# RG-LRU stage: order and gating of the sync engine's loads and stores in the channel-tile loop

A Trainium2 kernel in raw Bass, reviewed for correctness before it was run.

## The reference

~~~python
import math
import jax
import jax.numpy as jnp
from jax import lax
import numpy as np
D_MODEL = 1024
BATCH = 1
SEQ = 128
DEPTH = 1
DEC_BATCH = 1
DEC_SEQ = 2048
PAST_LEN = 128
GRID_W = 64
D_MIX = D_MODEL
D_RNN = D_MIX // 2
D_HY = D_MIX - D_RNN
N_RNN_HEADS = 8
RNN_HEAD_DIM = D_RNN // N_RNN_HEADS
RG_CONV_W = 4
RG_C = 8.0
HY_CONV_W = 3
HY_ORDER = 2
HY_BANDS = 16
HY_EMB = 1 + 2 * HY_BANDS
HY_FH = 64
HY_DECAY_TARGET = 1e-2
HY_DECAY_PCT_SHORT = 0.3
HY_DECAY_PCT_LONG = 1.5
D_FF = ((8 * D_MODEL // 3 + 127) // 128) * 128
FFN_CONV_W = 3
D_IN = 2 * D_RNN + 3 * D_HY
N_MOD = 6
EPS = 1e-6
kernel_name = 'hymba_rglru_hyena_prefix_dit_step'
def rms_norm(x, g):
    x32 = x.astype(jnp.float32)
    y = x32 * lax.rsqrt(jnp.mean(x32 * x32, axis=-1, keepdims=True) + EPS)
    return y.astype(x.dtype) * g
def dwconv1d(x, w, b):
    K = w.shape[0]
    L = x.shape[1]
    left = K // 2
    xp = jnp.pad(x, ((0, 0), (left, K - 1 - left), (0, 0)))
    out = xp[:, 0:L] * w[0]
    for k in range(1, K):
        out = out + xp[:, k:k + L] * w[k]
    return out + b
def dwconv2d_grid(x, w, b):
    B, L, C = x.shape
    rows = L // GRID_W
    xg = x.reshape(B, rows, GRID_W, C)
    y = lax.conv_general_dilated(xg, w[:, :, None, :], window_strides=(1, 1), padding='SAME',
                                 dimension_numbers=('NHWC', 'HWIO', 'NHWC'), feature_group_count=C)
    return y.reshape(B, L, C) + b
def _lin_combine(e1, e2):
    a1, b1 = e1
    a2, b2 = e2
    return a1 * a2, a2 * b1 + b2
def rglru(x, h0, gate_w, gate_b, a_param, reverse):
    B, L, _ = x.shape
    x32 = x.astype(jnp.float32)
    xh = x32.reshape(B, L, N_RNN_HEADS, RNN_HEAD_DIM)
    g = jnp.einsum('blhi,ghij->gblhj', xh, gate_w.astype(jnp.float32)).reshape(2, B, L, D_RNN)
    g = g + gate_b.astype(jnp.float32)[:, None, None, :]
    r = jax.nn.sigmoid(g[0])
    i = jax.nn.sigmoid(g[1])
    log_a = -RG_C * r * jax.nn.softplus(-a_param.astype(jnp.float32))
    a = jnp.exp(log_a)
    b = x32 * i * jnp.sqrt(-jnp.expm1(2.0 * log_a))
    A, Bc = lax.associative_scan(_lin_combine, (a, b), reverse=reverse, axis=1)
    return A * h0.astype(jnp.float32)[:, None, :] + Bc
def hyena_filter_fft(L, w1, b1, w2, b2, w3, freq):
    f32 = jnp.float32
    pos = jnp.arange(L, dtype=f32)
    t = pos / max(L - 1, 1)
    omega = 2.0 * math.pi * pos / L
    bands = jnp.linspace(1e-4, HY_BANDS - 1, HY_BANDS, dtype=f32)
    ang = omega[:, None] * bands[None, :]
    feats = jnp.concatenate([t[:, None], jnp.cos(ang), jnp.sin(ang)], axis=-1)
    fr = freq.astype(f32)
    h = jnp.sin(fr[0] * (feats @ w1.astype(f32) + b1.astype(f32)))
    h = jnp.sin(fr[1] * (h @ w2.astype(f32) + b2.astype(f32)))
    h = (h @ w3.astype(f32)).reshape(L, HY_ORDER, 2, D_HY)
    min_decay = math.log(HY_DECAY_TARGET) / HY_DECAY_PCT_LONG
    max_decay = math.log(HY_DECAY_TARGET) / HY_DECAY_PCT_SHORT
    deltas = jnp.abs(jnp.linspace(min_decay, max_decay, D_HY, dtype=f32))
    h = h * jnp.exp(-t[:, None] * deltas[None, :])[:, None, None, :]
    h_fwd = h[:, :, 0]
    h_bwd = h[:, :, 1]
    circ = jnp.concatenate([h_fwd, jnp.zeros((1, HY_ORDER, D_HY), f32), h_bwd[:0:-1]], axis=0)
    return jnp.fft.rfft(circ, axis=0)
def fft_long_conv(u, k_f, bias):
    L = u.shape[1]
    U = jnp.fft.rfft(u, n=2 * L, axis=1)
    y = jnp.fft.irfft(U * k_f[None], n=2 * L, axis=1)[:, :L]
    return y + u * bias.astype(jnp.float32)
def trunk_layer(x, mod, h0_f, h0_b, p, on_grid):
    shift1, scale1, gate1, shift2, scale2, gate2 = jnp.split(mod[:, None, :], N_MOD, axis=-1)
    xn = rms_norm(x, p['g_norm1']) * (1 + scale1) + shift1
    proj = xn @ p['w_in']
    x_r = proj[..., :D_RNN]
    y_r = proj[..., D_RNN:2 * D_RNN]
    hy_in = proj[..., 2 * D_RNN:]
    xc = dwconv1d(x_r, p['rg_conv_w'], p['rg_conv_b'])
    h_f = rglru(xc, h0_f, p['rg_gate_w'][0], p['rg_gate_b'][0], p['rg_a'][0], False)
    h_b = rglru(xc, h0_b, p['rg_gate_w'][1], p['rg_gate_b'][1], p['rg_a'][1], True)
    o_r = ((h_f + h_b) * jax.nn.gelu(y_r.astype(jnp.float32))).astype(x.dtype)
    hy = dwconv1d(hy_in, p['hy_conv_w'], p['hy_conv_b']).astype(jnp.float32)
    v, x1, x2 = jnp.split(hy, 3, axis=-1)
    k_f = hyena_filter_fft(x.shape[1], p['hf_w1'], p['hf_b1'], p['hf_w2'], p['hf_b2'], p['hf_w3'], p['hf_freq'])
    z = x1 * fft_long_conv(v, k_f[:, 0], p['hy_bias'][0])
    z = x2 * fft_long_conv(z, k_f[:, 1], p['hy_bias'][1])
    o_h = z.astype(x.dtype)
    o = jnp.concatenate([rms_norm(o_r, p['g_rnn_out']), rms_norm(o_h, p['g_hy_out'])], axis=-1) @ p['w_out']
    x = x + gate1 * o
    xn2 = rms_norm(x, p['g_norm2']) * (1 + scale2) + shift2
    a_ff, g_ff = jnp.split(xn2 @ p['w_up'], 2, axis=-1)
    if on_grid:
        g_ff = dwconv2d_grid(g_ff, p['ffn_conv_w'], p['ffn_conv_b'])
    else:
        g_ff = dwconv1d(g_ff, p['ffn_conv_w'][1], p['ffn_conv_b'])
    x = x + gate2 * ((jax.nn.gelu(g_ff) * a_ff) @ p['w_down'])
    return x, h_f[:, -1], h_b[:, 0]
def setup_inputs(seed: int = 0) -> dict:
    key = jax.random.key(seed)
    ks = iter(jax.random.split(key, 48))
    def nrm(shape, scale):
        return scale * jax.random.normal(next(ks), shape, jnp.float32)
    x_prompt = nrm((BATCH, SEQ, D_MODEL), 1.0)
    x_sample = nrm((DEC_BATCH, DEC_SEQ, D_MODEL), 1.0)
    state_rglru = nrm((DEC_BATCH, DEPTH, 2, D_RNN), 0.5)
    c = nrm((DEC_BATCH, D_MODEL), 1.0)
    c_ctx = nrm((D_MODEL,), 1.0)
    w_ada = nrm((DEPTH, D_MODEL, N_MOD * D_MODEL), 0.5 * D_MODEL ** -0.5)
    b_ada = nrm((DEPTH, N_MOD * D_MODEL), 0.02)
    g_norm1 = 1.0 + nrm((DEPTH, D_MODEL), 0.02)
    g_norm2 = 1.0 + nrm((DEPTH, D_MODEL), 0.02)
    w_in = nrm((DEPTH, D_MODEL, D_IN), D_MODEL ** -0.5)
    rg_conv_w = nrm((DEPTH, RG_CONV_W, D_RNN), RG_CONV_W ** -0.5)
    rg_conv_b = nrm((DEPTH, D_RNN), 0.02)
    rg_gate_w = nrm((DEPTH, 2, 2, N_RNN_HEADS, RNN_HEAD_DIM, RNN_HEAD_DIM), RNN_HEAD_DIM ** -0.5)
    rg_gate_b = nrm((DEPTH, 2, 2, D_RNN), 0.02)
    u = jax.random.uniform(next(ks), (DEPTH, 2, D_RNN), jnp.float32, 0.9, 0.999)
    a_base = u ** (1.0 / RG_C)
    rg_a = jnp.log(a_base) - jnp.log1p(-a_base)
    hy_conv_w = nrm((DEPTH, HY_CONV_W, 3 * D_HY), HY_CONV_W ** -0.5)
    hy_conv_b = nrm((DEPTH, 3 * D_HY), 0.02)
    hf_w1 = nrm((DEPTH, HY_EMB, HY_FH), HY_EMB ** -0.5)
    hf_b1 = nrm((DEPTH, HY_FH), 0.1)
    hf_w2 = nrm((DEPTH, HY_FH, HY_FH), HY_FH ** -0.5)
    hf_b2 = nrm((DEPTH, HY_FH), 0.1)
    hf_w3 = nrm((DEPTH, HY_FH, HY_ORDER * 2 * D_HY), HY_FH ** -0.5)
    hf_freq = 1.0 + nrm((DEPTH, 2, HY_FH), 0.1)
    hy_bias = nrm((DEPTH, HY_ORDER, D_HY), 0.5)
    g_rnn_out = 1.0 + nrm((DEPTH, D_RNN), 0.02)
    g_hy_out = 1.0 + nrm((DEPTH, D_HY), 0.02)
    w_out = nrm((DEPTH, D_MIX, D_MODEL), D_MIX ** -0.5)
    w_up = nrm((DEPTH, D_MODEL, 2 * D_FF), D_MODEL ** -0.5)
    ffn_conv_w = nrm((DEPTH, FFN_CONV_W, FFN_CONV_W, D_FF), 1.0 / FFN_CONV_W)
    ffn_conv_b = nrm((DEPTH, D_FF), 0.02)
    w_down = nrm((DEPTH, D_FF, D_MODEL), D_FF ** -0.5)
    g_final = 1.0 + nrm((D_MODEL,), 0.02)
    return {'x_prompt': x_prompt, 'x_sample': x_sample, 'state_rglru': state_rglru, 'c': c, 'c_ctx': c_ctx,
            'w_ada': w_ada, 'b_ada': b_ada, 'g_norm1': g_norm1, 'g_norm2': g_norm2, 'w_in': w_in,
            'rg_conv_w': rg_conv_w, 'rg_conv_b': rg_conv_b, 'rg_gate_w': rg_gate_w, 'rg_gate_b': rg_gate_b,
            'rg_a': rg_a, 'hy_conv_w': hy_conv_w, 'hy_conv_b': hy_conv_b, 'hf_w1': hf_w1, 'hf_b1': hf_b1,
            'hf_w2': hf_w2, 'hf_b2': hf_b2, 'hf_w3': hf_w3, 'hf_freq': hf_freq, 'hy_bias': hy_bias,
            'g_rnn_out': g_rnn_out, 'g_hy_out': g_hy_out, 'w_out': w_out, 'w_up': w_up,
            'ffn_conv_w': ffn_conv_w, 'ffn_conv_b': ffn_conv_b, 'w_down': w_down, 'g_final': g_final}
def reference(x_prompt, x_sample, state_rglru, c, c_ctx, w_ada, b_ada, g_norm1, g_norm2, w_in,
              rg_conv_w, rg_conv_b, rg_gate_w, rg_gate_b, rg_a, hy_conv_w, hy_conv_b, hf_w1, hf_b1,
              hf_w2, hf_b2, hf_w3, hf_freq, hy_bias, g_rnn_out, g_hy_out, w_out, w_up,
              ffn_conv_w, ffn_conv_b, w_down, g_final):
    xp = x_prompt
    xs = x_sample
    zero_h = jnp.zeros((x_prompt.shape[0], D_RNN), jnp.float32)
    new_states = []
    for l in range(DEPTH):
        p = {'g_norm1': g_norm1[l], 'g_norm2': g_norm2[l], 'w_in': w_in[l],
             'rg_conv_w': rg_conv_w[l], 'rg_conv_b': rg_conv_b[l], 'rg_gate_w': rg_gate_w[l],
             'rg_gate_b': rg_gate_b[l], 'rg_a': rg_a[l], 'hy_conv_w': hy_conv_w[l], 'hy_conv_b': hy_conv_b[l],
             'hf_w1': hf_w1[l], 'hf_b1': hf_b1[l], 'hf_w2': hf_w2[l], 'hf_b2': hf_b2[l], 'hf_w3': hf_w3[l],
             'hf_freq': hf_freq[l], 'hy_bias': hy_bias[l], 'g_rnn_out': g_rnn_out[l], 'g_hy_out': g_hy_out[l],
             'w_out': w_out[l], 'w_up': w_up[l], 'ffn_conv_w': ffn_conv_w[l], 'ffn_conv_b': ffn_conv_b[l],
             'w_down': w_down[l]}
        mod_ctx = jax.nn.silu(c_ctx)[None, :] @ w_ada[l] + b_ada[l]
        mod_lat = jax.nn.silu(c) @ w_ada[l] + b_ada[l]
        xp, hf_last, hb_first = trunk_layer(xp, mod_ctx, zero_h, zero_h, p, False)
        new_states.append(jnp.stack([hf_last, hb_first], axis=1).astype(x_prompt.dtype))
        xs, _, _ = trunk_layer(xs, mod_lat, state_rglru[:, l, 0], state_rglru[:, l, 1], p, True)
    y_prompt = rms_norm(xp, g_final)
    y_sample = rms_norm(xs, g_final)
    new_state_rglru = jnp.stack(new_states, axis=1)
    return (y_prompt, y_sample, new_state_rglru)
_drawn_inputs = setup_inputs
def setup_inputs(seed=0):
    import zlib
    import numpy as np
    out = dict(_drawn_inputs(seed))
    spreads = {}
    factors = {'state_rglru': 6.789,
     'g_norm1': 5.988,
     'g_norm2': 8.0,
     'rg_gate_b': 16.941,
     'g_rnn_out': 27.318,
     'g_hy_out': 24.629,
     'ffn_conv_b': 8.0,
     'g_final': 8.033,
     'rg_conv_b': 2.984}
    for name, (base, spread) in spreads.items():
        noise = np.random.default_rng([zlib.crc32(name.encode()), seed]).standard_normal(out[name].shape)
        drawn = base * np.exp(spread * noise) if base else spread * noise
        out[name] = jnp.asarray(drawn.astype(out[name].dtype))
    for name, factor in factors.items():
        out[name] = (out[name] * factor).astype(out[name].dtype)
    return out
~~~

## The kernel before

This version passed the check below.

Parts that the change does not touch are left out, as marked.

~~~python
import math
from contextlib import ExitStack
import numpy as np
import concourse.bass as bass
from concourse import mybir
from concourse.alu_op_type import AluOpType as ALU
F32 = mybir.dt.float32
F32R = mybir.dt.float32r
ACT = mybir.ActivationFunctionType
P = 128
D_MODEL = 1024
KM = D_MODEL // P
SEQ_LAT, SEQ_CTX = 2048, 128
T = SEQ_LAT + SEQ_CTX
GRID_W = 64
GRID_H = SEQ_LAT // GRID_W
D_RNN = D_HY = 512
CT = D_RNN // P
D_FF = 2816
KF = D_FF // P
HY_BANDS = 16
N_MOD = 6
EPS = 1e-6
RG_C = 8.0
N_CONV = 4 * CT
N_IN = 5 * CT
TOKEN_BLOCKS = [(0, 448), (448, 448), (896, 448), (1344, 448), (1792, 384)]
NB = len(TOKEN_BLOCKS)
CTX_AT = SEQ_LAT
POS_LAT, POS_CTX = 2 * SEQ_LAT, 2 * SEQ_CTX
POS = POS_LAT + POS_CTX
POS_BLOCKS = [(s, min(512, POS - s)) for s in range(0, POS, 512)]
ROW_TILES = POS // P
PARAMS = {}
# ... lines 35 to 38 left out
N_PARAMS = sum(w for _, w in PARAMS.values())
SHIFT1, SCALE1, GATE1, SHIFT2, SCALE2, GATE2 = (KM * j for j in range(N_MOD))
LAT, CTX = 0, 1
PAD_AT_LAT, PAD_AT_CTX = 2, 2 + SEQ_LAT + 3
PAD_LEN = PAD_AT_CTX + SEQ_CTX + 1
# ... lines 44 to 54 left out
NORM_BLOCKS = [(s, min(256, T - s)) for s in range(0, T, 256)]
NNB = len(NORM_BLOCKS)
SCALED_SLOTS = 4
# ... lines 58 to 61 left out
def norm_buffers(sb, norm_sems, tag, groups, sum_bank, rstd_banks, lent):
# ... lines 63 to 65 left out
    for name in starts:
        starts[name] += (16 * len(NORM_BLOCKS[int(name[-1])::3]) if name.startswith("x_loaded")
                         else NNB * (3 if groups == 1 else 2) if name == "folded"
                         else NNB if name in ("summed", "mean_ready", "inverse_ready", "root_ready", "rstd_ready") else KM * NNB)
# ... lines 70 to 84 left out
def norm_load(sp, nb, source, b):
# ... lines 86 to 88 left out
    sp.dma_start(nb["x"][b % 3][:, :, :w], source.rearrange("k p t -> p k t")[:, :, s:s + w])\
      .then_inc(nb["sems"][f"x_loaded{b % 3}"], 16)
def norm_scalar(nc, act, nb, shift, xh):
    def square(b, k):
        if k == 0:
            norm_wait(act, nb, f"x_loaded{b % 3}", 16 * (b // 3 + 1))
            if b:
                norm_wait(act, nb, "summed", b)
# ... lines 97 to 252 left out
def modulation(nc, sem, d, keep):
# ... lines 254 to 260 left out
    with ExitStack() as ctx:
        def sb(name, shape, dt=F32):
            return ctx.enter_context(nc.sbuf_tensor(name, shape, dt))
# ... lines 264 to 273 left out
        ps = ctx.enter_context(nc.psum_tensor("mod_psum", [2, 2, 512], F32))
        turned = ctx.enter_context(nc.psum_tensor("mod_turned", [P, N_MOD * KM, 2], F32))
        ps_mlp = ctx.enter_context(nc.psum_tensor("mlp_psum", [P, 4, 512], F32))
# ... lines 277 to 369 left out
                    nc.vector.scalar_tensor_tensor(out=x, in0=k, scalar=-two_pi_lo, in1=x,
                                                   op0=ALU.mult, op1=ALU.add).then_inc(turns_done, 1)
                    dve.wait_ge(turns_done, n + 1)
                    nc.vector.tensor_scalar(x, x, pi_below, -pi_below, ALU.min, ALU.max).then_inc(angle_ready, 1)
                n = 0
                for c in range(chunks):
                    dve.wait_ge(chunk_done, c + 1)
                    at = c * width
                    nc.vector.tensor_tensor(rows[:, at:at + width], ps[:, c % 2, :], bias[:, at:at + width],
                                            ALU.add).then_inc(row_done, 1)
                    for layer, b in mlp_order[c]:
                        reduce_angle(n, layer, b)
                        n += 1
                dve.wait_ge(turn_done, 1)
                own.done(nc.vector.tensor_copy(mod[:], turned[:]))
                own.wait()
                for scale, at, g in ((scale1, SCALE1, "g1"), (scale2, SCALE2, "g2")):
                    g0, gw = PARAMS[g]
                    gain = params[:, g0:g0 + gw].unsqueeze(2).broadcast_to([P, KM, 2])
                    own.done(nc.vector.scalar_tensor_tensor(out=scale[:], in0=mod[:, at:at + KM, :], scalar=1.0,
                                                            in1=gain, op0=ALU.add, op1=ALU.mult))
            @block.gpsimd
            def _(pool):
                nc.gpsimd.memset(w1[:], 0.0).then_inc(mlp_zeroed, 1)
                nc.gpsimd.memset(w2[:], 0.0).then_inc(mlp_zeroed, 1)
                nc.gpsimd.memset(ones[:], 1.0).then_inc(ones_done, 1)
                nc.gpsimd.memset(keep["zero"][:], 0.0).then_inc(ones_done, 1)
                pool.wait_ge(ones_done, 2)
            @block.tensor
            def _(pe):
                pe.wait_ge(silu_done, 1)
                n = 0
                for c in range(chunks):
                    for layer, b in mlp_order[c]:
                        s, w = POS_BLOCKS[b]
                        if n == 0:
                            pe.wait_ge(mlp_loaded, 32)
                            pe.wait_ge(feats_loaded, 16)
                        if layer == 1:
                            pe.wait_ge(sine_done, flat.index((0, b)) + 1)
                        if n >= 4:
                            pe.wait_ge(angle_step, (n - 4) * (sine_steps - 1) + 1)
                        pe.matmul(ps_mlp[:, n % 4, :w], (w2 if layer else w1)[:], feats[:, s:s + w],
                                  start=True, stop=True).then_inc(mlp_mm, 1)
                        n += 1
                    pe.wait_ge(w_loaded[c % 3], c // 3 * 16 + 16)
                    if c >= 2:
                        pe.wait_ge(row_done, c - 1)
                    for k in range(KM):
                        last = pe.matmul(ps[:, c % 2, :], act_c[:, k, :], wada[:, c % 3, k, :],
                                         start=(k == 0), stop=(k == KM - 1))
                    last.then_inc(chunk_done, 1)
                pe.wait_ge(row_done, chunks)
                for j in range(N_MOD * KM):
                    last = pe.transpose(turned[:, j, :], rows[:, j * P:(j + 1) * P], ident[0:2, 0:2])
                last.then_inc(turn_done, 1)
def in_proj(nc, sem, d, keep):
    with ExitStack() as ctx:
        def sb(name, shape, dt=F32):
            return ctx.enter_context(nc.sbuf_tensor(name, shape, dt))
        def psum(name, shape, dt=F32):
            return ctx.enter_context(nc.psum_tensor(name, shape, dt))
        xh, xl = sb("xh", [P, KM, T], F32R), sb("xl", [P, KM, T], F32R)
        padded = sb("padded", [P, PAD_LEN])
        norm_banks, banks = psum("in_norm_banks", [P, 3, 512]), psum("in_banks", [P, NB, 512])
        nb = norm_buffers(sb, keep["norm_sems"], "in", 1, norm_banks[:, 0], [norm_banks[:, 1], norm_banks[:, 2]],
                          padded)
        wb = weight_buffers(sb, sem, keep["zero"], "in")
        result = sb("in_result", [P, T])
        bank_free, pads_zero, tap_done, result_ready, result_stored = (sem(x) for x in (
            "in_bank_free", "in_pads_zero", "in_tap_done", "in_result_ready", "in_result_stored"))
        params, ones = keep["params"], keep["ones"]
        shift = keep["mod"][:, SHIFT1:SHIFT1 + KM, :]
        cw0, cb0 = PARAMS["cw"][0], PARAMS["cb"][0]
        with nc.Block() as block:
            @block.sync
            def _(sp):
                norm_load(sp, nb, d["xT"], 0)
                sp.dma_start(wb["whole"][:], d["w_in"][0]).then_inc(wb["loaded"], 16)
                norm_load(sp, nb, d["xT"], 1)
                sp.wait_ge(wb["ready"], 1)
                sp.dma_start(wb["whole"][:], d["w_in"][1]).then_inc(wb["loaded"], 16)
                for b in range(2, NNB):
                    norm_load(sp, nb, d["xT"], b)
                with sp.Fori(2, N_IN) as n:
                    sp.wait_ge(wb["ready"], n)
                    sp.dma_start(wb["whole"][:], d["w_in"][n]).then_inc(wb["loaded"], 16)
                    sp.wait_ge(result_ready, n - 1)
                    sp.dma_start(d["pre"][n - 2], result[:]).then_inc(result_stored, 16)
                for n in range(N_IN - 2, N_IN):
                    sp.wait_ge(result_ready, n + 1)
                    sp.dma_start(d["pre"][n], result[:]).then_inc(result_stored, 16)
                sp.wait_ge(result_stored, 16 * (N_IN + 1))
            @block.scalar
            def _(act):
                norm_scalar(nc, act, nb, shift, xh)
                act.wait_ge(pads_zero, 1)
                with act.Fori(0, N_CONV) as n:
                    for b, (s, w) in enumerate(TOKEN_BLOCKS):
                        act.wait_ge(wb["block_done"], n * NB + b + 1)
                        for at, width, m in segments(s, w):
                            to = at + (PAD_AT_LAT if m == LAT else PAD_AT_CTX - CTX_AT)
                            last = nc.scalar.activation(padded[:, to:to + width], banks[:, b, at - s:at - s + width],
                                                        ACT.Copy)
                        last.then_inc(bank_free, 1)
                    act.wait_ge(result_ready, n + 1)
                with act.Fori(N_CONV, N_IN) as n:
                    act.wait_ge(result_stored, n * 16 + 16)
                    for b, (s, w) in enumerate(TOKEN_BLOCKS):
                        act.wait_ge(wb["block_done"], n * NB + b + 1)
                        nc.scalar.activation(result[:, s:s + w], banks[:, b, :w],
                                             ACT.Gelu_apprx_tanh).then_inc(bank_free, 1)
                    act.wait_ge(bank_free, n * NB + NB)
                    act.sem_inc(result_ready, 1)
            @block.vector
            def _(dve):
                norm_vector(nc, dve, nb, keep["scale1"], shift, xh, xl)
                nc.vector.memset(padded[:], 0.0).then_inc(pads_zero, 1)
                dve.sem_inc(result_stored, 16)
                with dve.Fori(0, N_CONV) as n:
                    own = Steps(dve, tap_done, n * 3)
                    dve.wait_ge(bank_free, n * NB + NB)
                    dve.wait_ge(result_stored, n * 16 + 16)
                    for tap in range(4):
                        weight = params[:, bass.ds(n * 4 + (cw0 + tap), 1)]
                        for to, at, width in ((0, 0, SEQ_LAT), (CTX_AT, PAD_AT_CTX - PAD_AT_LAT, SEQ_CTX)):
                            x, y = padded[:, at + tap:at + tap + width], result[:, to:to + width]
                            if tap == 0:
                                last = nc.vector.tensor_scalar(y, x, weight, params[:, bass.ds(n + cb0, 1)],
                                                               ALU.mult, ALU.add)
                            else:
                                last = nc.vector.scalar_tensor_tensor(out=y, in0=x, scalar=weight, in1=y,
                                                                      op0=ALU.mult, op1=ALU.add)
                        if tap < 3:
                            own.done(last)
                            own.wait()
                        else:
                            last.then_inc(result_ready, 1)
            @block.gpsimd
            def _(pool):
                norm_and_weight_splits(nc, pool, nb, wb, N_IN)
            @block.tensor
            def _(pe):
                def first_product(b):
                    s, w = TOKEN_BLOCKS[b]
                    if b == 0:
                        pe.wait_ge(wb["ready"], 1)
                    wait_for_block(pe, nb, b)
                    product_block(pe, banks[:, b, :w], wb, 0, xh, xl, s, w)
                def unit(n, u):
                    pe.wait_ge(wb["ready"], n + 1)
                    for b, (s, w) in enumerate(TOKEN_BLOCKS):
                        pe.wait_ge(bank_free, (n - 1) * NB + b + 1)
                        product_block(pe, banks[:, b, :w], wb, u, xh, xl, s, w)
                norm_tensor(pe, nb, ones, keep["ident"], first_product)
                unit(1, 1)
                with pe.Fori(1, N_IN // 2) as pair:
                    for u in range(2):
                        unit(pair * 2 + u, u)
def rglru(nc, sem, d, keep):
    with ExitStack() as ctx:
        def sb(name, shape, dt=F32):
            return ctx.enter_context(nc.sbuf_tensor(name, shape, dt))
        gate_w = sb("gate_w", [P, 4 * CT, P])
        x, gy = sb("rg_x", [P, 2, T]), sb("rg_gelu_y", [P, 2, T])
        r, i, a, s2 = (sb(name, [P, 2, 2, T]) for name in ("rg_r", "rg_i", "rg_a", "rg_s"))
        states = sb("rg_states", [P, CT, 2])
        banks = ctx.enter_context(nc.psum_tensor("rg_banks", [P, 8, 512], F32))
        zeroed, w_loaded, gate_mm, gate_done = (sem(q) for q in ("rg_zeroed", "rg_w_loaded", "rg_gate_mm", "rg_gate_done"))
        x_loaded, y_loaded = [sem("rg_x_loaded0"), sem("rg_x_loaded1")], [sem("rg_y_loaded0"), sem("rg_y_loaded1")]
        decay_done, squared, one_minus, root_done, gated, input_ready, scanned, summed, out_ready, stored, state_done = (
            sem("rg_" + q) for q in ("decay_done", "squared", "one_minus", "root_done", "gated", "input_ready",
                                     "scanned", "summed", "out_ready", "stored", "state_done"))
        params = keep["params"]
        gb0, h00 = PARAMS["gate_b"][0], PARAMS["h0"][0]
        with nc.Block() as block:
            @block.sync
            def _(sp):
                sp.dma_start(x[:, 0], d["pre"][0]).then_inc(x_loaded[0], 16)
                sp.wait_ge(zeroed, 1)
                for half in range(2):
                    q = slice(64 * half, 64 * half + 64)
                    sp.dma_start(gate_w[q, :, q], d["gate_w"][half]).then_inc(w_loaded, 16)
                for ct in range(CT):
                    if ct >= 2:
                        sp.wait_ge(out_ready, ct - 1)
                        sp.dma_start(d["mixed"][ct - 2], s2[:, ct % 2, 0]).then_inc(stored, 16)
                    if ct:
                        sp.dma_start(x[:, ct % 2], d["pre"][ct]).then_inc(x_loaded[ct % 2], 16)
                    sp.dma_start(gy[:, ct % 2], d["pre"][N_CONV + ct]).then_inc(y_loaded[ct % 2], 16)
                for ct in (CT - 2, CT - 1):
                    sp.wait_ge(out_ready, ct + 1)
                    sp.dma_start(d["mixed"][ct], s2[:, ct % 2, 0]).then_inc(stored, 16)
                sp.wait_ge(state_done, 2 * CT)
                sp.dma_start(d["states"], states[:]).then_inc(stored, 16)
                sp.wait_ge(stored, 16 * (CT + 1))
            @block.tensor
            def _(pe):
                pe.wait_ge(w_loaded, 32)
                for ct in range(CT):
                    pe.wait_ge(x_loaded[ct % 2], ct // 2 * 16 + 16)
                    for dg in range(4):
                        for b, (s, w) in enumerate(TOKEN_BLOCKS):
                            n = (ct * 4 + dg) * NB + b
                            if n >= 8:
                                pe.wait_ge(gate_done, n - 7)
                            pe.matmul(banks[:, n % 8, :w], gate_w[:, dg * CT + ct, :], x[:, ct % 2, s:s + w],
                                      start=True, stop=True).then_inc(gate_mm, 1)
            @block.scalar
            def _(act):
                def gates(ct):
                    if ct >= 2:
                        act.wait_ge(input_ready, 2 * (ct - 1))
                    for dg in range(4):
                        direction, gate = dg // 2, dg % 2
                        for b, (s, w) in enumerate(TOKEN_BLOCKS):
                            n = (ct * 4 + dg) * NB + b
                            act.wait_ge(gate_mm, n + 1)
                            nc.scalar.activation((r, i)[gate][:, ct % 2, direction, s:s + w], banks[:, n % 8, :w],
                                                 ACT.Sigmoid,
                                                 bias=params[:, gb0 + dg * CT + ct:gb0 + dg * CT + ct + 1])\
                              .then_inc(gate_done, 1)
                def decays(ct):
                    if ct >= 2:
                        act.wait_ge(scanned, 4 * (ct - 1))
                    act.wait_ge(gate_done, (ct + 1) * 4 * NB)
                    for direction in range(2):
                        at = direction * CT + ct
                        n = 2 * ct + direction
                        gate = r[:, ct % 2, direction]
                        nc.scalar.activation(a[:, ct % 2, direction], gate, ACT.Exp,
                                             scale=keep["nsp8"][:, at:at + 1]).then_inc(decay_done, 1)
                        act.wait_ge(decay_done, 2 * n + 1)
                        nc.scalar.activation(gate, gate, ACT.Tanh, scale=keep["sp8"][:, at:at + 1]).then_inc(decay_done, 1)
                def roots(ct):
                    for direction in range(2):
                        act.wait_ge(one_minus, 2 * ct + direction + 1)
                        nc.scalar.activation(s2[:, ct % 2, direction], s2[:, ct % 2, direction],
                                             ACT.Sqrt).then_inc(root_done, 1)
                gates(0)
                for ct in range(CT):
                    decays(ct)
                    if ct + 1 < CT:
                        gates(ct + 1)
                    roots(ct)
            @block.gpsimd
            def _(pool):
                nc.gpsimd.memset(gate_w[:], 0.0).then_inc(zeroed, 1)
                for ct in range(CT):
                    for direction in range(2):
                        n = 2 * ct + direction
                        if ct >= 2:
                            pool.wait_ge(stored, 16 * (ct - 1))
                        pool.wait_ge(decay_done, 2 * n + 1)
                        nc.gpsimd.tensor_tensor(s2[:, ct % 2, direction], a[:, ct % 2, direction], a[:, ct % 2, direction],
                                                ALU.mult).then_inc(squared, 1)
                        nc.gpsimd.tensor_tensor(i[:, ct % 2, direction], i[:, ct % 2, direction], x[:, ct % 2],
                                                ALU.mult).then_inc(gated, 1)
            @block.vector
            def _(dve):
                def one_less_squares(ct):
                    for direction in range(2):
                        n = 2 * ct + direction
                        dve.wait_ge(decay_done, 2 * n + 2)
                        dve.wait_ge(squared, n + 1)
                        square = s2[:, ct % 2, direction]
                        nc.vector.scalar_tensor_tensor(out=square, in0=square, scalar=1.0, in1=r[:, ct % 2, direction],
                                                       op0=ALU.add, op1=ALU.mult).then_inc(one_minus, 1)
                def scans(ct):
                    for direction in range(2):
                        n = 2 * ct + direction
                        dve.wait_ge(gated, n + 1)
                        dve.wait_ge(root_done, n + 1)
                        nc.vector.tensor_tensor(s2[:, ct % 2, direction], s2[:, ct % 2, direction],
                                                i[:, ct % 2, direction], ALU.mult).then_inc(input_ready, 1)
                        dve.wait_ge(input_ready, n + 1)
                        h0 = params[:, h00 + direction * CT + ct:h00 + direction * CT + ct + 1]
                        for lo, hi, start in ((0, CTX_AT, h0), (CTX_AT, T, 0.0)):
                            views = [t[:, ct % 2, direction, lo:hi] for t in (s2, a, s2)]
                            if direction:
                                views = [v[:, ::-1] for v in views]
                            nc.vector.tensor_tensor_scan(*views, start, ALU.mult, ALU.add).then_inc(scanned, 1)
                        dve.wait_ge(scanned, 2 * n + 2)
                        end = T - 1 if direction == 0 else CTX_AT
                        nc.vector.tensor_copy(states[:, ct, direction:direction + 1],
                                              s2[:, ct % 2, direction, end:end + 1]).then_inc(state_done, 1)
                    dve.wait_ge(state_done, 2 * ct + 2)
                    dve.wait_ge(y_loaded[ct % 2], ct // 2 * 16 + 16)
                    result = s2[:, ct % 2, 0]
                    nc.vector.tensor_tensor(result, result, s2[:, ct % 2, 1], ALU.add).then_inc(summed, 1)
                    dve.wait_ge(summed, ct + 1)
                    nc.vector.tensor_tensor(result, result, gy[:, ct % 2], ALU.mult).then_inc(out_ready, 1)
                for ct in range(CT):
                    one_less_squares(ct)
                    scans(ct)
def interleave(*lists):
    keyed = [((i + 0.5) / len(x), n, i) for n, x in enumerate(lists) for i in range(len(x))]
    return [lists[n][i] for _, n, i in sorted(keyed)]
CONV_FORWARD = ([("turn_rows", j) for j in range(4)] + [("first", j) for j in range(8)]
                + [("turn_back", j) for j in range(8)] + [("second", j) for j in range(8)])
CONV_BACK = ([("back1", j) for j in range(8)] + [("turn_pairs", j) for j in range(8)]
             + [("back2", j) for j in range(4)])
FILTER_FIRST = [x for j in range(8) for x in (("taps", j), ("f_first", j))]
FILTER_SECOND = [x for j in range(8) for x in (("f_turn_back", j), ("f_second", j))]
CTX_FORWARD = [("ctx_turn", 0), ("ctx_forward", 0)]
CTX_BACK = [("ctx_back", 0)]
CTX_TAPS, CTX_FILTER = [("ctx_taps", 0)], [("ctx_filter", 0)]
BATCHES = {"turn_rows": 4, "first": 8, "turn_back": 8, "second": 8, "back1": 8, "turn_pairs": 8, "back2": 4,
           "taps": 8, "f_first": 8, "f_turn_back": 8, "f_second": 8,
           "ctx_turn": 1, "ctx_forward": 1, "ctx_back": 1, "ctx_taps": 1, "ctx_filter": 1}
ONLY_FILTER = FILTER_FIRST[:8] + CTX_TAPS + FILTER_FIRST[8:] + FILTER_SECOND + CTX_FILTER
ONLY_CONV = interleave(CONV_FORWARD, CTX_FORWARD) + interleave(CONV_BACK, CTX_BACK)
BOTH = (interleave(CONV_FORWARD, FILTER_FIRST, [CTX_FORWARD[0], CTX_TAPS[0], CTX_FORWARD[1]])
        + interleave(CONV_BACK, FILTER_SECOND, [CTX_BACK[0], CTX_FILTER[0]]))
CONV_CHAIN = CONV_FORWARD + CONV_BACK
def hyena(nc, sem, d, keep):
    with ExitStack() as ctx:
        def sb(name, shape, dt=F32):
            return ctx.enter_context(nc.sbuf_tensor(name, shape, dt))
        hidden = sb("hy_hidden", [P, POS])
        first_t, second_t = sb("first_table", [P, 2, 256]), sb("second_table", [P, 32, P])
        back1_t, back2_t = sb("back1_table", [P, 32, P]), sb("back2_table", [P, 64])
        ctx_fwd, ctx_inv = sb("ctx_forward_table", [P, 2, 2, P]), sb("ctx_back_table", [P, 2, P])
        decay = sb("decay", [P, ROW_TILES, P])
        w3 = sb("mlp_w3", [P, 2, 2, P])
        z = sb("hy_z", [P, T])
        gates = sb("hy_gates", [P, 2, T])
        rows = sb("hy_rows", [P, 16, P])
        spectrum_c = sb("hy_by_channel", [P, 64, 64])
        spectrum_p = sb("hy_by_slot", [P, 32, P])
        swapped = sb("hy_swapped", [P, 2, 4, P])
        gated = rows[:, 0:8].rearrange("p (j q) c -> p j (q c)", j=2)
        taps = sb("taps", [P, 2, 4, P])
        f_by_channel = sb("f_by_channel", [P, 64, 64])
        f_by_slot = sb("f_by_slot", [P, 2, 4, P])
        f_re, f_im = sb("filter_re", [P, 32, P]), sb("filter_im", [P, 32, P])
        ctx_rows, ctx_y, ctx_tmp = sb("ctx_rows", [P, P]), sb("ctx_y", [P, 2, P]), sb("ctx_tmp", [P, 2, P])
        ctx_taps, ctx_f = sb("ctx_taps", [P, 2, P]), sb("ctx_f", [P, 3, P])
        conv_bank = ctx.enter_context(nc.psum_tensor("conv_bank", [P, 4, 512], F32))
        filter_bank = ctx.enter_context(nc.psum_tensor("filter_bank", [P, 2, 512], F32))
        ctx_bank = ctx.enter_context(nc.psum_tensor("ctx_bank", [P, 2, 512], F32))
        mm = {q: sem(f"{q}_mm") for q in BATCHES}
        out = {q: sem(f"{q}_out") for q in BATCHES}
        tables_loaded, w3_zeroed = sem("hy_tables_loaded"), sem("w3_zeroed")
        z_loaded, gates_loaded, z_stored = sem("hy_z_loaded"), sem("hy_gates_loaded"), sem("hy_z_stored")
        decay_loaded, w3_loaded = sem("decay_loaded"), sem("w3_loaded")
        swap_ready, cross_ready, slots_ready = sem("swap_ready"), sem("cross_ready"), sem("slots_ready")
        re_ready, im_step = sem("filter_re_ready"), sem("filter_im_step")
        biased, ctx_step, ctx_biased, ctx_copied = (sem(q) for q in ("hy_biased", "ctx_step", "ctx_biased", "ctx_copied"))
        params, ident = keep["params"], keep["ident"]
        hb0 = PARAMS["hy_b"][0]
        def each_turn(engine, batch, both=True):
            for stage, j in ONLY_FILTER:
                batch(stage, j, 0, 0, None, 0)
            with engine.Fori(0, CT - 1) as ct:
                for order in range(2):
                    for stage, j in BOTH:
                        batch(stage, j, ct, order, ct * 2 + order, ct * 2 + (order + 1))
            for order in range(2):
                for stage, j in (BOTH, ONLY_CONV)[order]:
                    batch(stage, j, CT - 1, order, 2 * (CT - 1) + order, 2 * (CT - 1) + order + 1)
        with nc.Block() as block:
            @block.sync
            def _(sp):
                def load_filter_inputs(ct):
                    sp.dma_start(decay[:], d["decay"][ct]).then_inc(decay_loaded, 16)
                    for order in range(2):
                        sp.dma_start(w3[0:64, order], d["mlp_w3"][order][ct]).then_inc(w3_loaded, 16)
                def load_conv_inputs(ct):
                    sp.dma_start(z[:], d["pre"][ct + CT]).then_inc(z_loaded, 16)
                    for order in range(2):
                        sp.dma_start(gates[:, order], d["pre"][ct + (2 + order) * CT]).then_inc(gates_loaded, 16)
                sp.wait_ge(w3_zeroed, 1)
                sp.dma_start(hidden[:], d["hidden"]).then_inc(tables_loaded, 16)
# ... lines 744 to 939 left out
            def _(pool):
                nc.gpsimd.memset(w3[:], 0.0).then_inc(w3_zeroed, 1)
                def batch(stage, j, ct, order, turn, f_turn):
# ... lines 943 to 946 left out
                    elif stage == "back2":
# ... lines 948 to 951 left out
                        view = lambda t: t.rearrange("p (m b) -> p m b", b=32)[:, :, at]
                        nc.gpsimd.tensor_tensor(view(z[:, :SEQ_LAT]), gated[:, j % 2].rearrange("p (m b) -> p m b", b=8),
                                                view(gates[:, order, :SEQ_LAT]), ALU.mult).then_inc(out[stage], 1)
                each_turn(pool, batch)
            @block.vector
            def _(dve):
                def batch(stage, j, ct, order, turn, f_turn):
# ... lines 959 to 973 left out
                    elif stage == "back2":
# ... lines 975 to 977 left out
                        nc.vector.scalar_tensor_tensor(
                            out=gated[:, j % 2].rearrange("p (m b) -> p m b", b=8),
                            in0=z[:, :SEQ_LAT].rearrange("p (m b) -> p m b", b=32)[:, :, 8 * j:8 * j + 8], scalar=bias,
                            in1=bank.rearrange("p (b m) -> p m b", b=8), op0=ALU.mult, op1=ALU.add).then_inc(biased, 1)
# ... lines 982 to 1037 left out
def out_proj(nc, sem, d, keep):
    with ExitStack() as ctx:
        def sb(name, shape, dt=F32):
            return ctx.enter_context(nc.sbuf_tensor(name, shape, dt))
        def psum(name, shape, dt=F32):
            return ctx.enter_context(nc.psum_tensor(name, shape, dt))
# ... lines 1044 to 1049 left out
        bank_free, added, stored = sem("out_bank_free"), sem("out_added"), sem("out_stored")
        x_loaded = [sem("residual_loaded0"), sem("residual_loaded1")]
        params, mod = keep["params"], keep["mod"]
        go0 = PARAMS["go"][0]
        gain = params[:, go0:go0 + KM].unsqueeze(2).broadcast_to([P, KM, 2])
        with nc.Block() as block:
            @block.sync
            def _(sp):
# ... lines 1058 to 1064 left out
                for n in range(KM):
# ... lines 1066 to 1070 left out
                    if n >= 2:
                        sp.wait_ge(added, (n - 1) * NB)
                        sp.dma_start(d["x1"][n - 2], x[:, n % 2]).then_inc(stored, 16)
                        sp.wait_ge(stored, 16 * (n - 1))
                    sp.dma_start(x[:, n % 2], d["xT"][n]).then_inc(x_loaded[n % 2], 16)
                for n in (KM - 2, KM - 1):
                    sp.wait_ge(added, (n + 1) * NB)
# ... lines 1078 to 1100 left out
            def _(dve):
                norm_vector(nc, dve, nb, gain, None, xh, xl)
                for n in range(KM):
                    dve.wait_ge(x_loaded[n % 2], n // 2 * 16 + 16)
                    for b, (s, w) in enumerate(TOKEN_BLOCKS):
                        dve.wait_ge(wb["block_done"], n * NB + b + 1)
# ... lines 1107 to 1112 left out
def ffn_up(nc, sem, d, keep):
    pitch = GRID_W + 2
    with ExitStack() as ctx:
        def sb(name, shape, dt=F32):
            return ctx.enter_context(nc.sbuf_tensor(name, shape, dt))
        def psum(name, shape, dt=F32):
            return ctx.enter_context(nc.psum_tensor(name, shape, dt))
# ... lines 1120 to 1243 left out
DOWN_W = 272
DOWN_BLOCKS = T // DOWN_W
def ffn_down(nc, sem, d, keep):
    with ExitStack() as ctx:
        def sb(name, shape, dt=F32):
            return ctx.enter_context(nc.sbuf_tensor(name, shape, dt))
# ... lines 1250 to 1256 left out
        banks = ctx.enter_context(nc.psum_tensor("down_banks", [P, KM, 512], F32))
        w_loaded = [sem(f"down_w_loaded{slot}") for slot in range(3)]
        w_hi, w_ready = sem("down_w_hi"), sem("down_w_ready")
        h_loaded = [sem(f"down_h_loaded{slot}") for slot in range(4)]
        h_hi, h_ready, k_done, added, x_loaded = (sem("down_" + q) for q in ("h_hi", "h_ready", "k_done", "added", "x_loaded"))
        squared, summed, total_ready, inverse_step, root_ready, result_ready, stored = (
            sem("down_" + q) for q in ("squared", "summed", "total_ready", "inverse_step", "root_ready",
# ... lines 1264 to 1281 left out
        SQUARES_AT, SUMS_AT, INVERSE_AT, ROOT_AT, RESULTS_AT, STORE_AT, RELOAD_AT = 1, 2, 11, 12, 13, 18, 21
        with nc.Block() as block_:
            @block_.sync
            def _(sp):
# ... lines 1286 to 1290 left out
                def load_x(block):
                    sp.dma_start(x[:], all_tiles(d["x1"], block)).then_inc(x_loaded, 16)
                def store_y(block):
                    sp.wait_ge(result_ready, block * KM + KM)
# ... lines 1295 to 1368 left out
            def _(dve):
# ... lines 1370 to 1373 left out
                def add_residual(block, last_block=False):
                    dve.wait_ge(x_loaded, block * 16 + 16)
                    for m in range(KM):
                        dve.wait_ge(k_done, block * per_block + (per_block + KF + m))
# ... lines 1378 to 1492 left out
def build(nc, d):
    with ExitStack() as ctx:
        def sem(name):
            return ctx.enter_context(nc.semaphore(name))
        keep = {name: ctx.enter_context(nc.sbuf_tensor(name, shape, F32)) for name, shape in (
# ... lines 1498 to 1556 left out
SCRATCH = {"pre": [N_IN, P, T], "mixed": [KM, P, T], "x1": [KM, P, T], "hidden_ff": [KF, P, T], "hidden": [P, POS]}
OUTPUTS = {"y": [KM, P, T], "states": [P, CT, 2]}
def kernel(**inputs):
# ... lines 1560 to 1563 left out
    d = {name: nc.dram_tensor(name + "_in", list(a.shape), F32, kind="ExternalInput").ap() for name, a in arrays.items()}
    d.update({name: nc.dram_tensor(name + "_dram", shape, F32, kind="Internal").ap() for name, shape in SCRATCH.items()})
    d.update({name: nc.dram_tensor(name + "_out", shape, F32, kind="ExternalOutput").ap()
# ... lines 1567 to 1574 left out
~~~

## The change

The RG-LRU stage walks four channel tiles with two slots each for `x`, `gy`, the gates and the scan buffers. The change fetches the next tile's `x` as soon as the last consumer of that slot, the Pool product counted by `gated`, has finished. It no longer waits until the whole earlier tile has its output. The gate matmuls of tile `ct` can then start while the vector engine is still scanning and summing tile `ct - 2`.

~~~diff
--- before.py
+++ after.py
@@ -551,12 +551,14 @@
                     q = slice(64 * half, 64 * half + 64)
                     sp.dma_start(gate_w[q, :, q], d["gate_w"][half]).then_inc(w_loaded, 16)
                 for ct in range(CT):
                     if ct >= 2:
+                        sp.wait_ge(gated, 2 * (ct - 1))
+                    if ct:
+                        sp.dma_start(x[:, ct % 2], d["pre"][ct]).then_inc(x_loaded[ct % 2], 16)
+                    if ct >= 2:
                         sp.wait_ge(out_ready, ct - 1)
                         sp.dma_start(d["mixed"][ct - 2], s2[:, ct % 2, 0]).then_inc(stored, 16)
-                    if ct:
-                        sp.dma_start(x[:, ct % 2], d["pre"][ct]).then_inc(x_loaded[ct % 2], 16)
                     sp.dma_start(gy[:, ct % 2], d["pre"][N_CONV + ct]).then_inc(y_loaded[ct % 2], 16)
                 for ct in (CT - 2, CT - 1):
                     sp.wait_ge(out_ready, ct + 1)
                     sp.dma_start(d["mixed"][ct], s2[:, ct % 2, 0]).then_inc(stored, 16)
~~~

## The check

The check is the build for the chip, then a run in the instruction-level simulator with its race detector on. The run must end, and the outputs must be finite and agree with the reference within bounds. The ways it can end:

A. it passes
B. a data race: two accesses to the same memory (SBUF, PSUM or DRAM) that nothing orders, a PSUM bank conflict among them
C. a semaphore race: a wait that different increments can meet, or an increment or clear that is not ordered with a wait and can change what the wait sees
D. deadlock or hang: instructions wait on each other for ever, whether the build finds the cycle, the simulator stops, or the run times out
E. NaN or inf turns up in an output or on the way
F. wrong values: finite, but they differ from the reference by more than the check allows
G. a read of memory that was never written or still holds another tile's data, or an access out of bounds
H. the build refuses the kernel: no space, an operand or instruction that the hardware rules do not allow, or a check of the builder such as low-precision accumulation
I. the chip stops the program with an error

## The review, before the run

CT = 4, so the changed path runs at ct = 2 and ct = 3. SP now waits `gated >= 2*(ct-1)`, loads `x[:, ct % 2]`, then waits `out_ready >= ct-1`, stores `mixed[ct-2]` and loads `gy`.

**Reuse of the x slot.** The slot has two readers.
- Pool reads x in `i * x` with `.then_inc(gated, 1)`, two increments per tile. After tile ct-2 the count is 2(ct-2)+2 = 2(ct-1), exactly the new threshold: 2 at ct=2 and 4 at ct=3.
- PE reads x in the gate matmuls, which SP does not wait for directly. The chain is matmul → `gate_mm` → sigmoid → `gate_done` → `act.wait_ge(gate_done, (ct + 1) * 4 * NB)` → Exp → `decay_done` → Pool `wait_ge(decay_done, 2 * n + 1)` → `gated`. All 20 matmuls of the tile have therefore finished. Safe.

**x_loaded.** There is one semaphore per slot. The second load on a slot is issued after PE passed its wait for 16, by the same chain. PE waits 32 for the second use. Safe.

**Orderings formerly implied by out_ready.** Tile 2 can now start before tile 0's output exists, so each slot reuse must stand alone.
- r and i: `gates(2)` waits `input_ready >= 2`. DVE has then read i for both directions of tile 0. It read r earlier in `one_less_squares(0)`, and ACT itself saw `one_minus` reach 2 in `roots(0)`. Safe.
- a: `decays(2)` waits `scanned >= 4`, which is two scans times two directions of tile 0. Pool's read of a precedes this through `squared`. Safe.
- s2: Pool's squares for tile 2 wait `stored >= 16`. That store follows `out_ready`, so the sum that reads direction 1 is also over. Safe if the count means `mixed[0]`.
- gy: its load still follows `out_ready >= ct-1`. Safe.
- PSUM banks: `gate_done >= n-7` covers item n-8, unchanged.

**Deadlock.** At ct=2 SP needs Pool tile 0, which needs nothing later from SP. At ct=3 it needs Pool tile 1, which has no `stored` wait because ct < 2. `out_ready >= 2` needs `roots(1)`, behind `gates(2)`, whose x load is already issued. Pool tile 2 needs `mixed[0]`, which SP issues before its `gated >= 4` wait. Pool tile 3 needs `stored >= 32`, issued before SP's tail. No cycle.

**Least trusted: `stored`.** It is one semaphore for all the stores, with intermediate Pool waits of 16 and 32. Formerly the x load of tile 2 was queued behind `mixed[0]`, and `out_ready >= 2` depended on that load. The issue of `mixed[1]` thus followed evidence from a later DMA on the same queue.

Now the x load goes first. No semaphore chain shows `mixed[0]` finished when `mixed[1]` is issued, and the same holds for `mixed[1]` and `mixed[2]`. The Trainium skill's DMA page warns that two in-flight DMAs on one semaphore can meet a wait with mixed partial counts.

Against a failure: the old version also had no direct wait on `stored` between those stores, yet it passed. Both stores leave on the SP queue in the same order. In time, a whole tile of vector scans lies between `out_ready` 1 and 2, against a store of about 1.1 MB. A checker that orders increments of one queue, or looks at stores actually in flight, accepts it. One that tracks the 16 engines separately could refuse it.

**Final counts.** Four mixed stores and one state store give 80 = 16*(CT+1).

**Shapes, dtypes, space, numerics.** The same DMAs and operands are only reordered. The first loads of both x slots still precede any read, so there is no uninitialised access.

Chances: A 70%, B 4%, C 20%, D 2%, E 0.5%, F 1.5%, G 1%, H 0.5%, I 0.5%.

Forecast: A

## The result

The version failed with a semaphore race.

~~~text
SemaphoreRace: SP (I-2210) increments semaphore 159:rg_stored from 16 to 32 and is not ordered after Pool (I-2604)'s wait for it >= 16, which can be met by SP (I-2205) (incremented it to 16) and also by this update: on hardware the wait may pass after either.
~~~

## The repair

A later version passed the same check. Against the failing version:

~~~diff
--- before.py
+++ after.py
@@ -531,46 +531,48 @@
         def sb(name, shape, dt=F32):
             return ctx.enter_context(nc.sbuf_tensor(name, shape, dt))
         gate_w = sb("gate_w", [P, 4 * CT, P])
         x, gy = sb("rg_x", [P, 2, T]), sb("rg_gelu_y", [P, 2, T])
         r, i, a, s2 = (sb(name, [P, 2, 2, T]) for name in ("rg_r", "rg_i", "rg_a", "rg_s"))
         states = sb("rg_states", [P, CT, 2])
         banks = ctx.enter_context(nc.psum_tensor("rg_banks", [P, 8, 512], F32))
         zeroed, w_loaded, gate_mm, gate_done = (sem(q) for q in ("rg_zeroed", "rg_w_loaded", "rg_gate_mm", "rg_gate_done"))
         x_loaded, y_loaded = [sem("rg_x_loaded0"), sem("rg_x_loaded1")], [sem("rg_y_loaded0"), sem("rg_y_loaded1")]
-        decay_done, squared, one_minus, root_done, gated, input_ready, scanned, summed, out_ready, stored, state_done = (
+        decay_done, squared, one_minus, root_done, gated, input_ready, scanned, summed, out_ready, state_done = (
             sem("rg_" + q) for q in ("decay_done", "squared", "one_minus", "root_done", "gated", "input_ready",
-                                     "scanned", "summed", "out_ready", "stored", "state_done"))
+                                     "scanned", "summed", "out_ready", "state_done"))
+        stored = [sem("rg_stored0"), sem("rg_stored1")]
         params = keep["params"]
         gb0, h00 = PARAMS["gate_b"][0], PARAMS["h0"][0]
         with nc.Block() as block:
             @block.sync
             def _(sp):
                 sp.dma_start(x[:, 0], d["pre"][0]).then_inc(x_loaded[0], 16)
                 sp.wait_ge(zeroed, 1)
                 for half in range(2):
                     q = slice(64 * half, 64 * half + 64)
                     sp.dma_start(gate_w[q, :, q], d["gate_w"][half]).then_inc(w_loaded, 16)
                 for ct in range(CT):
                     if ct >= 2:
                         sp.wait_ge(gated, 2 * (ct - 1))
                     if ct:
                         sp.dma_start(x[:, ct % 2], d["pre"][ct]).then_inc(x_loaded[ct % 2], 16)
                     if ct >= 2:
                         sp.wait_ge(out_ready, ct - 1)
-                        sp.dma_start(d["mixed"][ct - 2], s2[:, ct % 2, 0]).then_inc(stored, 16)
+                        sp.dma_start(d["mixed"][ct - 2], s2[:, ct % 2, 0]).then_inc(stored[ct % 2], 16)
                     sp.dma_start(gy[:, ct % 2], d["pre"][N_CONV + ct]).then_inc(y_loaded[ct % 2], 16)
                 for ct in (CT - 2, CT - 1):
                     sp.wait_ge(out_ready, ct + 1)
-                    sp.dma_start(d["mixed"][ct], s2[:, ct % 2, 0]).then_inc(stored, 16)
+                    sp.dma_start(d["mixed"][ct], s2[:, ct % 2, 0]).then_inc(stored[ct % 2], 16)
                 sp.wait_ge(state_done, 2 * CT)
-                sp.dma_start(d["states"], states[:]).then_inc(stored, 16)
-                sp.wait_ge(stored, 16 * (CT + 1))
+                sp.dma_start(d["states"], states[:]).then_inc(stored[0], 16)
+                sp.wait_ge(stored[0], 16 * (CT // 2 + 1))
+                sp.wait_ge(stored[1], 16 * (CT // 2))
             @block.tensor
             def _(pe):
                 pe.wait_ge(w_loaded, 32)
                 for ct in range(CT):
                     pe.wait_ge(x_loaded[ct % 2], ct // 2 * 16 + 16)
                     for dg in range(4):
                         for b, (s, w) in enumerate(TOKEN_BLOCKS):
                             n = (ct * 4 + dg) * NB + b
                             if n >= 8:
@@ -615,19 +617,19 @@
                         gates(ct + 1)
                     roots(ct)
             @block.gpsimd
             def _(pool):
                 nc.gpsimd.memset(gate_w[:], 0.0).then_inc(zeroed, 1)
                 for ct in range(CT):
                     for direction in range(2):
                         n = 2 * ct + direction
                         if ct >= 2:
-                            pool.wait_ge(stored, 16 * (ct - 1))
+                            pool.wait_ge(stored[ct % 2], 16 * (ct // 2))
                         pool.wait_ge(decay_done, 2 * n + 1)
                         nc.gpsimd.tensor_tensor(s2[:, ct % 2, direction], a[:, ct % 2, direction], a[:, ct % 2, direction],
                                                 ALU.mult).then_inc(squared, 1)
                         nc.gpsimd.tensor_tensor(i[:, ct % 2, direction], i[:, ct % 2, direction], x[:, ct % 2],
                                                 ALU.mult).then_inc(gated, 1)
             @block.vector
             def _(dve):
                 def one_less_squares(ct):
                     for direction in range(2):
~~~

## Why

**The two stores.** `stored` rises only at SP's `mixed` stores and at the final `states` store. The step from 0 to 16 is therefore `mixed[0]` in trip ct = 2, and the step from 16 to 32 is `mixed[1]` in trip ct = 3. The message's numbers agree: from I-2205 the code gives the `gy` load, the `gated` wait, the `x` load, the `out_ready` wait, then I-2210.

**The wait.** Pool's `pool.wait_ge(stored, 16 * (ct - 1))` asks for 16 at ct = 2, once per direction. The message does not say which of the two is I-2604. The wait protects slot 0 of `s2`, which Pool is about to overwrite while `mixed[0]` may still be reading it.

**What orders `mixed[1]`.** It is issued after `out_ready >= 2`, that is, after tile 1 on the vector engine. Tile 1 needs Pool's work for tile 1, which precedes the wait in question. So nothing places the second increment after Pool's wait. `SP` itself does not wait on `stored` between the two stores.

**What the change removed.** That gap existed before, but another order covered it. `out_ready` 2 needs `roots(1)`. ACT runs `roots(1)` after `gates(2)`, whose matmuls wait for `x_loaded[0]` to reach 32.

Formerly that x load stood behind `mixed[0]` on the SP queue. The load's full count therefore came before `mixed[1]` was issued. By the Trainium skill's DMA page, each engine's increment lands after that engine's earlier writes. Both transfers span 128 partitions and use all 16 engines, so the full count also meant that `mixed[0]` was finished.

The change puts the load ahead of `mixed[0]`, so its count now says nothing about that store. What follows `mixed[0]` on the queue is `gy` for tile 2 and x for tile 3, and `out_ready` 2 depends on neither. Both stores can be in flight, and the value 16 can be a mixture.

By the same reading the wait for 32 at ct = 3 has the same weakness against `mixed[2]`. The one report shown concerns the wait for 16, so this is inferred from the code and not seen in a run.

**The repair.** These lines cure the fault:
- `stored = [sem("rg_stored0"), sem("rg_stored1")]` and the increments on `stored[ct % 2]` put `mixed[0]` and `mixed[2]` on one semaphore, and `mixed[1]` and `mixed[3]` on the other.
- `pool.wait_ge(stored[ct % 2], 16 * (ct // 2))` asks for 16 at ct = 2 and at ct = 3, each on its own slot.

Now only `mixed[0]` can meet the wait at ct = 2. The next increment of `stored[0]` is `mixed[2]`, issued after `out_ready >= 3`. That needs Pool's tile 2 through `squared` and `gated`, which follow the wait. `mixed[3]` stands the same way to Pool's tile 3. This is a real ordering, not a silenced check.

The final waits, 16 * 3 = 48 and 16 * 2 = 32, only follow the split: three and two DMAs. The early x load and its `gated` wait remain in the passing version, so neither had to be undone.

**Not settled.** The checker's exact rule is not shown. That the old version passed because of the x-load chain is inferred from the code. It is the one ordering of the two stores that the change is found to remove.

## On a chip

Harm is possible but unlikely. By the skill's DMA page, two DMAs in flight on one semaphore can fill a count together, so Pool could overwrite `s2` slot 0 while one engine is still storing `mixed[0]`, and wrong values would result. That needs the store of about 1.1 MB to outlast a whole tile of vector work, and no chip run is shown.

## The review in hindsight

The review named the cause but chose another letter. Under "Least trusted: `stored`" it found the lost dependence on the x load and wrote "No semaphore chain shows `mixed[0]` finished when `mixed[1]` is issued". It cited the rule on two DMAs sharing a semaphore and gave C 20%.

The step that went wrong is "the old version also had no direct wait on `stored` between those stores, yet it passed." In the two paragraphs before, it had shown that the old version had an indirect order, and that the change took it away. The old pass was therefore no evidence for the new version.

A later argument, "In time, a whole tile of vector scans lies between", answers a question about order with a duration. The race report concerns order.

One more step would have strengthened the case for C: ask whether `mixed[1]` comes after Pool's wait for 16. `out_ready >= 2` needs Pool's work no further than tile 1, and the wait stands at the head of tile 2. With neither the store nor the wait ordered before the second increment, the shared count is open. The findings on slot reuse, deadlock and final counts raised nothing that the run or the repair contradicts.

## What to carry to other kernels

When a DMA is moved within a queue, list what its completion used to prove about the DMAs issued before it, and check who still proves it. For every wait on an intermediate count of a shared DMA semaphore, ask whether the next increment is ordered after that wait, or at least after the previous DMA has finished. If neither holds, consider a semaphore for each slot in flight, as in the repair, and ask the same question again for each of them. A pass before the change and a long gap in time do not stand in for that order.
